# A change to a kernel

A Trainium2 kernel in raw Bass. Each change is traced through the code before it is run; then its result is given, and at the end why.

## The inputs

From the reference program:

~~~python
D_MODEL = 1024
BATCH = 1
SEQ = 512
DEPTH = 2
HEAD_DIM = 64
A_HEADS = 8
B_HEADS = 4
DILATED_CONFIGS = ((128, 1), (512, 4), (2048, 16))
MAX_WINDOW = 2048
Q_BLOCK = 128
A_WIDTH = A_HEADS * HEAD_DIM
B_QK_WIDTH = B_HEADS * 2 * HEAD_DIM
B_V_WIDTH = B_HEADS * 2 * HEAD_DIM
ATTN_IN = 3 * A_WIDTH + 2 * B_QK_WIDTH + B_V_WIDTH
ATTN_OUT = A_WIDTH + B_V_WIDTH
ATTN_SPLITS = (A_WIDTH, 2 * A_WIDTH, 3 * A_WIDTH, 3 * A_WIDTH + B_QK_WIDTH, 3 * A_WIDTH + 2 * B_QK_WIDTH)
LRU_WIDTH = D_MODEL
LRU_BLOCKS = 8
LRU_BLOCK_WIDTH = LRU_WIDTH // LRU_BLOCKS
LRU_C = 8.0
REC_CONV = 4
FFN_DIM = 3 * D_MODEL
FFN_CONV = 3
N_EVEN = (DEPTH + 1) // 2
N_ODD = DEPTH // 2
NORM_EPS = 1e-6
NEG_INF = -1e30
CHUNK = 64
A_HEADS_2 = 4
A_W = A_HEADS_2 * HEAD_DIM
A_LEFT_CHUNKS = 8
A_MAX_REL = 128
B_Q_LORA = 256
B_KV_LORA = 128
B_NOPE = 64
B_ROPE = 32
B_V = 64
ROPE_THETA = 10000.0
C_HEADS = 4
C_W = C_HEADS * HEAD_DIM
FORGET_BIAS_MEAN = 3.0
CONV_CH = 256
CONV_K = 31
N_BRANCH = 4
def setup_inputs(seed=0):
    out = dict(first_inputs(seed))
    for name, value in second_inputs(seed + 1).items():
        if name != "x":
            out[name + "_2"] = value
    return out
def setup_inputs(seed=0):
    import zlib
    import numpy as np
    out = dict(_drawn_inputs(seed))
    spreads = {}
    factors = {'a_q_norm': 8.0,
     'a_k_norm': 8.0,
     'b_q_norm': 3.624,
     'b_k_norm': 3.981,
     'b_sub_norm': 3.399,
     'b_lam_q1': 8.0,
     'rec_norm': 4.439,
     'rec_gate_a_b': 8.0,
     'rec_gate_x_b': 8.0,
     'ffn_conv_b': 4.51,
     'b_gate_2': 8.0,
     'rel_bias_2': 5.346,
     'g_q_lat_2': 8.0,
     'g_kv_lat_2': 8.0,
     'b_dw_2': 4.952,
     'g_conv_ln_2': 9.099,
     'b_conv_ln_2': 26.928,
     'b_forget_2': 34.472,
     'g_ffn_2': 2.755}
    for name, (base, spread) in spreads.items():
        noise = np.random.default_rng([zlib.crc32(name.encode()), seed]).standard_normal(out[name].shape)
        drawn = base * np.exp(spread * noise) if base else spread * noise
        out[name] = __import__('jax').numpy.asarray(drawn.astype(out[name].dtype))
    for name, factor in factors.items():
        out[name] = (out[name] * factor).astype(out[name].dtype)
    return out
~~~

## The kernel

This version passes the check below. Parts that the changes do not touch are left out, as marked.

~~~python
import math
from contextlib import ExitStack
import numpy as np
import concourse.bass as bass
from concourse import mybir
F32 = mybir.dt.float32
F32R = mybir.dt.float32r
I32 = mybir.dt.int32
ALU = mybir.AluOpType
ACT = mybir.ActivationFunctionType
P = 128
S = 512
NB = 4
# ... lines 14 to 24 left out
    def tick(self, *events, by=1):
        self.n += by
        for event in events:
            self.at[event] = self.n
        return self.sem, by
class Blank:
    def then_inc(self, sem, by):
        pass
    def wait_ge(self, sem, value):
        pass
# ... lines 35 to 41 left out
    def wait_ge(self, signal, event=None):
        value = signal.n if event is None else signal.at[event] if self.counted else signal.at.get(event, 0)
        if self.seen.get(signal, 0) < value:
            self.seen[signal] = value
            self.on.wait_ge(signal.sem, value)
# ... lines 47 to 62 left out
def fixed_tables():
# ... lines 64 to 71 left out
    rope = np.zeros((P, 4), np.float32)
    j = np.arange(16, dtype=np.float32)
    inv = (np.float32(1.0) / (np.float32(10000.0) ** (j / np.float32(16)))).astype(np.float32)
    rope[64:128, 0] = np.tile(inv, 4)
# ... lines 76 to 88 left out
def program(nc, x_in, small_in, fixed_in, heads_in, rel_in, pos_in, out):
    lay, nsmall = small_layout()
    ctx = ExitStack()
    with ctx:
# ... lines 93 to 99 left out
        scratch = nc.dram_tensor("forget", [4, S], F32).ap()
        fgt = sb("fgt", [P, 6, 16])
        tiny = sb("tiny", [P, 256])
        hT = sb("hT", [P, 8, S])
# ... lines 104 to 114 left out
        tmp = sb("tmp", [P, 10, S])
# ... lines 116 to 122 left out
        banks = [ctx.enter_context(nc.psum_tensor(f"ps{i}", [P, S], F32)) for i in range(8)]
# ... lines 124 to 128 left out
        one1024, one256, one128, one1 = (ones[:, i, :] for i in range(4))
        eps = tiny[:, 0:1]
# ... lines 131 to 150 left out
        mean = signal("mean")
        score, turned, mixed = signal("score"), signal("turned"), signal("mixed")
        w_high = signal("w_high")
        high = signal("high")
        squared, rooted = signal("squared"), signal("rooted")
# ... lines 156 to 166 left out
        vec = signal("vec")
# ... lines 168 to 173 left out
        xr = [hi_lo(xs, k) for k in range(8)]
# ... lines 175 to 188 left out
        def mat(name, layer, c0, kn=8, segs=None, lead=()):
            return [(name, (layer,) + lead, P * k, segs or [(c0, c0 + P)]) for k in range(kn)]
# ... lines 191 to 193 left out
        for c in range(8):
            y["first", c] = (hid[:, 8 * (c // 4) + c % 4, :], hid[:, 8 * (c // 4) + 4 + c % 4, :])
        for layer in range(2):
            for c, pair in enumerate([(hid[:, 0, :], hid[:, 2, :]), (hid[:, 1, :], hid[:, 3, :]), hi_lo(hid, 12),
# ... lines 198 to 200 left out
        def attention_steps(stage, units, beside, behind=None):
            n_blocks = NB * units
            steps, later = [], []
            late = None
            for n in range(n_blocks + LAG):
                due, later = later[:1], later[1:]
                if n < n_blocks:
# ... lines 208 to 215 stand in the diff
                        steps.append(("mix", late))
                        later += ends_of(stage, late)
                        late = None
                    steps.append(("unturn", n - LAG))
                    if (n - LAG) % NB == NB - 1:
                        late = (n - LAG) // NB
                steps += (behind or {}).get(n, [])
            if late is not None:
                steps.append(("mix", late))
                later += ends_of(stage, late)
            for i, stage_ in enumerate(later):
                steps += beside.get(n_blocks + LAG + i, [])
# ... lines 228 to 241 stand in the diff
            return [("vb", (half, i, j)) for i in range(2) for j in range(2)]
        def behind_next(p, after):
# ... lines 244 to 250 stand in the diff
        parts0 += [[f] for f in unit_steps(6)] + behind_next(6, unit_steps(7))
        beside0 = {}
        for i, part in enumerate(parts0):
            beside0.setdefault(0 if i < 2 else i - 1 if i < 6 else i - 2, []).extend(part)
# ... lines 255 to 264 stand in the diff
        def qk_ready(n):
            return pairs.index((n // 4, n % 4 // 2)), n % 2
# ... lines 267 to 290 stand in the diff
            return [2 * u % 4, (2 * u + 1) % 4] if u < 4 else [u % 4]
        def blocks_of(u):
            return range(NB * u, NB * u + NB)
        tslots = [btab[:, 0, :], btab[:, 1, :], tmp[:, 8, :], tmp[:, 9, :]]
        def rel_table(k):
            return tmp[:, 1 + k, :]
        rec_banks = (0, 1, 2, 3, 6, 7, 4, 5)
# ... lines 298 to 304 left out
        def tensor(T):
            pe = T.on
            free = [None] * 8
            ring = {"banks": [5, 6, 7], "i": -1}
            def next_bank(key):
                ring["i"] = (ring["i"] + 1) % len(ring["banks"])
                bank_of[key] = ring["banks"][ring["i"]]
                return bank_of[key]
# ... lines 313 to 319 stand in the diff
                    if key not in place:
                        put(key, P, specs[k], (group, k0))
                    slab, at = place[key]
                    wh = w_hi[:, slab % NPAIR, at:at + P]
                    wl = w_lo[:, slab % NPAIR, at:at + P]
                    rh, rl = rhs[k]
                    T.wait_ge(w_low, slab)
                    operand(k)
                    if k == 0:
                        wait_bank(bank)
                    pe.matmul(banks[bank][:], wh, rh, start=(k == 0), stop=False)
                    pe.matmul(banks[bank][:], wh, rl, start=False, stop=False)
                    last = pe.matmul(banks[bank][:], wl, rh, start=False, stop=(k == len(specs) - 1))
# ... lines 333 to 338 stand in the diff
                t.then_inc(*mean.tick(event))
            def x_chunk(m):
                return lambda k: T.wait_ge(low, ("x", m, k))
            def root(m):
                T.wait_ge(summed, (m, 7))
                T.wait_ge(ready, "ones")
                wait_bank(7)
                sum_over(7, ("root", m), one1024, [tmp[:, 0, :]])
                free[7] = (rooted, ("root", m))
            def root_by_token(m):
                T.wait_ge(inverse, ("root", m))
                wait_bank(7)
                for b in range(NB):
                    t = pe.matmul(banks[7][:, b:b + 1], rt[0:1, P * b:P * b + P], ones[0:1, 3, 0:1], start=True, stop=True)
                t.then_inc(*mean.tick(("by_token", m)))
# ... lines 354 to 377 left out
            def scores(stage, n, lanes):
                i = n % NB
                w = P * (i + 1)
                for part in range(len(lanes[0])):
                    for k, mats in enumerate(lanes):
                        q, kk = mats[part]
                        first, last = part == 0, part == len(mats) - 1
# ... lines 385 to 390 left out
            def turn(stage, n):
                i, lam_ = n % NB, is_lam(stage, n // NB)
                for k in range(1 if lam_ else 2):
                    bk = turn_bank(stage, n, k)
                    T.wait_ge(weight, (stage, n, k))
                    T.wait_ge(l_common, "common")
                    wait_bank(bk)
# ... lines 398 to 448 left out
            def qk_turn(p):
# ... lines 450 to 465 left out
            pe.matmul(banks[7][:, 0:2], one1, lp, start=True, stop=True).then_inc(*mean.tick("lam"))
# ... lines 467 to 470 left out
            t.then_inc(*mean.tick("tokens"))
# ... lines 472 to 477 left out
            def y_first(k):
                T.wait_ge(low, ("y", "first", k))
            def out_first(o, k0, k1):
                linear(out_banks[o], ("attn_out", o), mat("attn_w_out", 0, P * o), [y["first", c] for c in range(8)],
                       y_first, k0, k1)
            for what, a in steps0:
# ... lines 484 to 492 left out
                elif what == "score":
                    u = a // NB
                    q, k_ = (u, 4 + u) if u < 4 else (4 + u, 8 + u)
                    if a % NB == 0:
# ... lines 497 to 499 left out
                    scores("first", a, [[(att[64 * h:64 * h + 64, q, :], att[64 * h:64 * h + 64, k_, :])] for h in range(2)])
                elif what == "turn":
                    turn("first", a)
                elif what == "mix":
                    if a < 4:
                        mix("first", a, lambda j, k: att[:, 16 + j, 128 * a + 64 * k:128 * a + 64 * k + 64],
                            lambda j: T.wait_ge(moved if j % 2 else vec, ("va", j)))
                    else:
# ... lines 508 to 531 stand in the diff
                        linear(bank, ("down", L, part, o), mat("ffn_w_down", L, P * o, 24)[12 * part:12 * part + 12],
                               [hi_lo(hid, k) for k in range(12)],
                               lambda k: T.wait_ge(low, ("hid", L, 12 * part + k)))
                        free[bank] = (resid, ("down", L, part, o))
            network(0, 1)
            def rec_0(c):
                bg, bx = 2 * (c % 2), 2 * (c % 2) + 1
                linear(bg, ("rec_g", c), mat("rec_w_in", 0, P * c), xr, x_chunk(2))
                free[bg] = (act, ("rec_g", c))
                if c == 0:
                    root(2)
                linear(bx, ("rec_x", c), mat("rec_w_in", 0, 1024 + P * c), xr, x_chunk(2))
                free[bx] = (taps, ("rec", c))
            def rec_1(c):
                pair = hi_lo(hid, 8 + c % 2)
                for bank, name, gate in ((4, "rec_a", "rec_gate_a_w"), (5, "rec_i", "rec_gate_x_w")):
                    linear(bank, (name, c), [(gate, (0, c), 0, [(0, P)])], [pair], lambda k: T.wait_ge(low, ("rec_x", c)))
                    free[bank] = (act, (name, c))
            def rec_out(o, k0, k1):
                linear(rec_banks[o], ("rec_out", o), mat("rec_w_out", 0, P * o),
                       [(hid[:, c, :], hid[:, 8 + c, :]) for c in range(8)],
                       lambda k: T.wait_ge(pool, ("rec_y", k)), k0, k1)
# ... lines 554 to 564 left out
            def hybrid(L):
                m = 4 + 2 * L
                va_segs = [(512, 768), (1696, 1952)]
                def plain(key, c0=0, segs=None):
                    bk = next_bank(key)
                    linear(bk, key, mat("w_in_2", L, c0, segs=segs), xr, x_chunk(m))
                    return bk
                def c_head(n, c0):
                    bk = plain(("c_head", L, n), c0)
                    free[bk] = (scaled, ("c_head", L, n))
                def gated(n, c):
# ... lines 576 to 589 left out
                for what, a in steps2:
                    if what == "latent":
                        bk = plain(("latent", L, a), (768, 896, 1024)[a])
                        free[bk] = (scaled, ("latent", L, a))
                    elif what == "latent_norms":
                        for which, (lhs, parts) in enumerate(((one256, (0, 1)), (one128, (2,)))):
                            bk = next_bank(("latent_norm", L, which))
                            for n in parts:
                                T.wait_ge(squared, ("latent", L, n))
                            wait_bank(bk)
                            sum_over(bk, ("latent", L, which), lhs, [att[:, 11 + n, :] for n in parts])
                            free[bk] = (rooted, ("latent", L, which))
                    elif what == "rope":
                        bk = plain(("rope", L), segs=[(1952, 1956), 60, (1152, 1184), (1168, 1184), (1152, 1168)])
                        free[bk] = (vec, ("rope", L))
                    elif what == "b_key":
                        bk = next_bank(("b_key", L, a))
# ... lines 607 to 609 left out
                    elif what == "b_query":
                        q0 = 96 * a
                        bk = next_bank(("b_query", L, a))
# ... lines 613 to 616 left out
                    elif what == "b_values":
# ... lines 618 to 624 left out
                        for half in range(2):
                            bk = next_bank(("b_values", L, half))
                            wait_bank(bk)
# ... lines 628 to 638 left out
                    elif what == "d_input":
                        c, half = a
                        bk = plain(("d", L, c, half), (1956, 2212)[half] + P * c)
# ... lines 642 to 648 left out
                    elif what == "conv_var":
                        for c in range(2):
                            T.wait_ge(squared, ("conv", L, c))
# ... lines 652 to 658 left out
                    elif what == "score":
                        u, c = a // NB, a // NB % 2
                        lanes = []
                        for k in range(2):
                            o = 64 * k
                            if u < 2:
                                if a % NB == 0:
                                    T.wait_ge(scaled, ("c_head", L, c))
                                    T.wait_ge(scaled, ("c_head", L, 2 + c))
                                lanes.append([(att[o:o + 64, c, :], att[o:o + 64, 2 + c, :])])
                            elif u < 4:
                                h = 2 * c + k
                                if a % NB == 0:
                                    T.wait_ge(moved, ("b_query", L, h))
                                    T.wait_ge(vec, ("b_query", L, h))
                                    T.wait_ge(moved if h % 2 else vec, ("b_key", L, h))
                                    T.wait_ge(moved if h else vec, ("rope_key", L, h))
                                lanes.append([(att[0:96, 8 + h, :], att[0:96, 12 + h, :])])
                            else:
                                p0 = 64 * k + 32 * c
                                if a % NB == 0:
                                    T.wait_ge(scaled, ("c_head", L, 4 + c))
                                    T.wait_ge(scaled, ("c_head", L, 6 + c))
# ... lines 682 to 687 left out
                    elif what == "mix":
                        u, c = a, a % 2
                        if u in (2, 3):
                            mix(L, u, lambda j, k: att[:, 20 + j // 2, 256 * (j % 2) + 128 * c + 64 * k:
                                                       256 * (j % 2) + 128 * c + 64 * k + 64],
                                lambda j: T.wait_ge(moved if j // 2 else vec, ("b_values", L, j // 2)))
# ... lines 694 to 704 left out
                for part in range(2):
# ... lines 706 to 711 left out
                    for o in range(8):
                        bank = (0, 1, 2, 3)[o % 4]
                        linear(bank, ("down2", L, part, o), mat("w_down_2", L, P * o, 32)[16 * part:16 * part + 16],
                               [hi_lo(hid, k) for k in range(16)],
                               lambda k: T.wait_ge(low, ("hid2", L, 16 * part + k)))
# ... lines 717 to 720 left out
        def scalar(A):
            ac = A.on
            high_done = {"n": 0}
            def slab_high(n):
# ... lines 725 to 727 left out
                ac.activation(w_hi[:, n % NPAIR, :], raw[:, n % NRAW, :], ACT.Copy).then_inc(*w_high.tick(n))
# ... lines 729 to 733 left out
            def unit_weights(group, i):
                while high_done["n"] < opens[group, 0][i] + NPAIR:
                    slab_high(high_done["n"])
                    high_done["n"] += 1
            def square_chunk(m, c):
                gname, g0 = gains[m]
                if m == 0:
                    A.wait_ge(l_x[c // 2], "x")
                    A.wait_ge(l_small, "small")
                else:
                    A.wait_ge(resid, ("chunk", m, c))
                if gname:
                    ac.activation(xr[c][0], hT[:, c, :], ACT.Identity, scale=col(gname, g0 + c)).then_inc(
# ... lines 747 to 753 stand in the diff
                else:
                    if c > 2:
                        A.wait_ge(summed, (m, c - 2))
                    ac.activation(tmp[:, 1 + c % 2, :], hT[:, c, :], ACT.Square).then_inc(*squared.tick(("x", m, c)))
            def root(m):
                A.wait_ge(mean, ("root", m))
                A.wait_ge(ready, "ones")
                if m > 1:
                    A.wait_ge(inverse, ("root", m - 1))
                ac.activation(tmp[:, 3, :], banks[7][:], ACT.Sqrt, bias=eps, scale=1.0).then_inc(*rooted.tick(("root", m)))
            def copy(dst, src, event, scale=1.0):
                ac.activation(dst, src, ACT.Copy, scale=scale).then_inc(*moved.tick(event))
            def take_high(dst, src, event):
                ac.activation(dst, src, ACT.Copy).then_inc(*high.tick(event))
# ... lines 768 to 783 left out
            ac.dma_start(small[:], small_in).then_inc(*l_small.tick("small", by=16))
            for q in range(4):
                ac.dma_start(hT[:, 2 * q:2 * q + 2, :], x_in[:, 2 * q:2 * q + 2, :]).then_inc(*l_x[q].tick("x", by=16))
            ac.dma_start(common[:], fixed_in).then_inc(*l_common.tick("common", by=16))
            ac.dma_start(rp[64:128, :].bitcast(I32), pos_in.broadcast_to([64, S])).then_inc(*l_pos.tick("pos", by=16))
# ... lines 789 to 793 left out
            def qk(p, i, j):
# ... lines 795 to 801 left out
                ac.activation(tmp[:, 4 + i, :], banks[pair_banks[p][i]][:], ACT.Square).then_inc(*squared.tick(("qk", p, i)))
            def qk_root(p):
                A.wait_ge(vec, ("qk_mean", p))
                ac.activation(head_sum[p % 2], head_sum[p % 2], ACT.Sqrt).then_inc(*rooted.tick(("qk", p)))
            def qk_turn(p):
# ... lines 807 to 811 left out
            def values_out(group, event, bank0, dst):
                for b in (1, 3):
                    A.wait_ge(product, (group, "block", b))
                    copy(dst(b), banks[bank0 + b][:], event + (b,), scale=rtok[:, b:b + 1])
            weights("va")
            A.wait_ge(mean, "lam")
            ac.activation(le, banks[7][:, 0:2], ACT.Exp).then_inc(*act.tick("lam"))
            A.wait_ge(mean, "tokens")
            A.wait_ge(ready, "ones")
            ac.activation(rtok, banks[4][:, 0:NB], ACT.Sqrt, bias=eps, scale=1.0).then_inc(*rooted.tick("tokens"))
# ... lines 822 to 830 left out
            for what, a in steps0:
# ... lines 832 to 845 left out
                elif what == "score":
                    rise("first", a)
                elif what == "unturn":
                    unturn("first", a, [0])
                elif what == "mix":
                    A.wait_ge(mixed, ("first", a))
                    if a < 4:
                        take_high(y["first", a][0], banks[4][:], ("y", "first", a))
                    else:
                        if a > 4:
                            A.wait_ge(mean, ("sub", a - 1))
                        ac.activation(tmp[:, 1, :], banks[4][:], ACT.Square).then_inc(*squared.tick(("sub", a)))
                elif what == "submean":
                    A.wait_ge(mean, ("sub", a))
                    if a > 4:
                        A.wait_ge(low, ("y", "first", a - 1))
                    ac.activation(tmp[:, 2, :], banks[7][:], ACT.Sqrt, bias=eps,
                                  scale=1.0).then_inc(*rooted.tick(("sub", a)))
                elif what == "subnorm":
                    A.wait_ge(vec, ("subnorm", a))
                    take_high(y["first", a][0], tmp[:, 2, :], ("y", "first", a))
                elif what == "out":
                    weights(("attn_out", a[0]), a[1])
            for o in range(8):
                weights(("attn_out", o), 7 if o < 6 else 0)
                if o:
# ... lines 872 to 874 left out
            ac.activation(s2, s2, ACT.Exp, scale=-1.0).then_inc(*act.tick("softplus"))
            def network(L, m):
                bc = lay["ffn_conv_b"][0] + 48 * L
                wc = lay["ffn_conv_w"][0] + 144 * L
                for part in range(2):
                    for c in range(12 * part, 12 * part + 12):
                        for half in range(2):
# ... lines 882 to 885 left out
                            A.wait_ge(scaled, ("up", L, c, half))
                            if c >= 3:
                                A.wait_ge(low, ("hid", L, c - 3))
                            ac.activation(tmp[:, 4 + j % 6, :], banks[j % 6][:], ACT.Identity,
                                          bias=small[:, bc + ch:bc + ch + 1],
# ... lines 891 to 893 left out
                        A.wait_ge(taps, ("up", L, c, 0))
                        ac.activation(g, g, ACT.Gelu_apprx_tanh).then_inc(*act.tick(("gelu", L, c)))
# ... lines 896 to 906 left out
            def rec_0(c):
# ... lines 908 to 913 left out
                ac.activation(att[:, c, :], banks[bg][:], ACT.Gelu_apprx_tanh).then_inc(*act.tick(("rec_g", c)))
# ... lines 915 to 921 left out
            def rec_1(c):
# ... lines 923 to 928 left out
                ac.activation(r, banks[4][:], ACT.Tanh, bias=hb[:, c:c + 1], scale=0.5).then_inc(*act.tick(("rec_a", c)))
                A.wait_ge(product, ("rec_i", c))
                ac.activation(gi, banks[5][:], ACT.Tanh, bias=hb[:, 8 + c:9 + c], scale=0.5).then_inc(*act.tick(("rec_i", c)))
                A.wait_ge(vec, "softplus")
                A.wait_ge(act, ("rec_a", c))
                ac.activation(r, r, ACT.Tanh, bias=sp8[:, c:c + 1], scale=sp8[:, c:c + 1]).then_inc(*act.tick(("rec_t", c)))
                A.wait_ge(act, ("rec_t", c))
                ac.activation(u, r, ACT.Sqrt).then_inc(*act.tick(("rec_u", c)))
# ... lines 937 to 955 left out
            ac.activation(rp[64:128, :], tmp[64:128, 4, :], ACT.Sin).then_inc(*act.tick("rope"))
            def hybrid(L):
                m = 4 + 2 * L
                def gated(n, c, i):
# ... lines 960 to 964 left out
                    ac.activation(tmp[:, 6 + i % 2, :], banks[bank_of["gate", L, n, c]][:], ACT.Sigmoid,
                                  bias=col("b_gate", 32 * L + 8 * n + c)).then_inc(*act.tick(("gate", L, n, c)))
# ... lines 967 to 973 left out
                for what, a in steps2:
                    if what == "latent":
                        weights(("latent", L, a))
                        A.wait_ge(scaled, ("latent", L, a))
                        ac.activation(att[:, 11 + a, :], att[:, 8 + a, :], ACT.Square).then_inc(*squared.tick(("latent", L, a)))
                    elif what == "latent_norms":
                        for which in range(2):
                            A.wait_ge(mean, ("latent", L, which))
                            ac.activation(tmp[:, 4 + which, :], banks[bank_of["latent_norm", L, which]][:], ACT.Sqrt,
                                          bias=eps, scale=1.0).then_inc(*rooted.tick(("latent", L, which)))
# ... lines 984 to 992 left out
                    elif what == "b_key":
                        weights(("b_key", L, a))
                        if a % 2:
                            A.wait_ge(product, ("b_key", L, a))
                            copy(att[0:64, 12 + a, :], banks[bank_of["b_key", L, a]][0:64, :], ("b_key", L, a))
                    elif what == "b_values":
                        weights(("b_values", L))
                        A.wait_ge(product, ("b_values", L, 1))
                        copy(att[:, 21, :], banks[bank_of["b_values", L, 1]][:], ("b_values", L, 1))
                    elif what == "b_query":
                        weights(("b_query", L, a))
                        A.wait_ge(product, ("b_query", L, a))
                        copy(att[0:64, 8 + a, :], banks[bank_of["b_query", L, a]][0:64, :], ("b_query", L, a))
                    elif what == "d_input":
                        c, half = a
                        weights(("d", L, c, half))
                        if half:
                            A.wait_ge(scaled, ("d", L, c))
                            ac.activation(tmp[:, 8 + c, :], banks[bank_of["d", L, c, 1]][:], ACT.Tanh, scale=0.5).then_inc(
# ... lines 1012 to 1016 left out
                    elif what == "conv_var":
                        for c in range(2):
                            A.wait_ge(vec, ("centred", L, c))
                            ac.activation(tmp[:, 1 + c, :], dcon[:, c, :], ACT.Square).then_inc(*squared.tick(("conv", L, c)))
                    elif what == "conv_norm":
                        A.wait_ge(mean, ("conv_var", L))
                        ac.activation(tmp[:, 4, :], banks[0][:], ACT.Sqrt, bias=eps, scale=1.0).then_inc(
# ... lines 1024 to 1032 left out
                    elif what == "forget" and a == "f2":
                        A.wait_ge(vec, ("f1", L))
                        ac.activation(fgt[:, 2, :], fgt[:, 2, :], ACT.Exp, scale=-1.0).then_inc(*act.tick(("f2", L)))
                    elif what == "tap" and a[0] == 1 and a[1]:
# ... lines 1037 to 1041 left out
                        ac.activation(z, uu[:, c, 0:S - n], ACT.Copy, scale=col("w_dw", 62 * L + 31 * c + 30 - n)).then_inc(
# ... lines 1043 to 1060 left out
                for part in range(2):
                    for c in range(16 * part, 16 * part + 16):
# ... lines 1063 to 1067 left out
                        ac.activation(b, b, ACT.Square).then_inc(*act.tick(("up2", L, c)))
# ... lines 1069 to 1081 left out
            for c in range(8):
                A.wait_ge(vec, ("final", c))
                ac.dma_start(out[:, c, :], tmp[:, 1 + c, :]).then_inc(*l_out[c].tick("out", by=16))
            for c in range(8):
                A.wait_ge(l_out[c], "out")
        def vector(V):
            ve = V.on
            def chain(t):
                t.then_inc(*step.tick())
# ... lines 1091 to 1093 left out
            def chunk(m, c):
                gname, g0 = gains[m]
                hi, lo = xr[c]
                if m == 0 and c % 2:
                    V.wait_ge(l_x[c // 2], "x")
                    if c > 2:
                        V.wait_ge(summed, (m, c - 2))
                    chain(ve.tensor_tensor(tmp[:, 1 + c % 2, :], hT[:, c, :], hT[:, c, :], ALU.mult))
                    mine = True
                else:
                    mine = False
                if gname:
# ... lines 1106 to 1112 stand in the diff
                        V.wait_ge(squared, ("x", m, c))
                    if c > 1:
                        V.wait_ge(summed, (m, c - 1))
                    else:
                        V.wait_ge(squared, ("x", m, 0))
                    ve.tensor_tensor(tmp[:, 0, :], tmp[:, 0, :], tmp[:, 1 + c % 2, :], ALU.add).then_inc(
                        *summed.tick((m, c)))
            def residual(bank, o, event, m, before, emit=True):
# ... lines 1121 to 1123 left out
                ve.tensor_tensor(hT[:, o, :], banks[bank][:], hT[:, o, :], ALU.add).then_inc(*resid.tick(event, ("chunk", m, o)))
                last_sum[o] = event
            last_sum = [None] * 8
            def root(m):
                V.wait_ge(rooted, ("root", m))
                ve.reciprocal(rt[:], tmp[:, 3, :]).then_inc(*inverse.tick(("root", m)))
            def scale(bank, group, m, event):
                V.wait_ge(product, group)
                V.wait_ge(inverse, ("root", m))
                ve.tensor_tensor(banks[bank][:], banks[bank][:], rt[:], ALU.mult).then_inc(*scaled.tick(event))
            def by_token(m, last_use):
                V.wait_ge(mean, ("by_token", m))
                for event in last_use:
                    V.wait_ge(moved, event)
                ve.tensor_copy(rtok, banks[7][:, 0:NB]).then_inc(*vec.tick(("by_token", m)))
            def values_out(group, event, bank0, dst):
                for b in (0, 2):
                    V.wait_ge(product, (group, "block", b))
                    ve.tensor_scalar(dst(b), banks[bank0 + b][:], rtok[:, b:b + 1], None, ALU.mult).then_inc(
                        *vec.tick(event + (b,)))
            def minimum(stage, n, tables, wait_tables):
                w = P * (n % NB + 1)
                for k in range(2):
# ... lines 1147 to 1153 left out
                    elif stage == 0:
                        V.wait_ge(turned, ("first", 31, 0))
# ... lines 1156 to 1205 left out
            def qk(p, i, j):
# ... lines 1207 to 1210 left out
                V.wait_ge(squared, ("qk", p, i))
# ... lines 1212 to 1219 left out
            def qk_norm(p):
                r = head_sum[p % 2]
                V.wait_ge(rooted, ("qk", p))
# ... lines 1223 to 1231 left out
            def qk_turn(p):
# ... lines 1233 to 1236 left out
                ve.tensor_scalar(att[:, 4 * kind + 2 * half + 1, :], banks[pair_banks[p][1]][:], g, None, ALU.mult).then_inc(
                    *vec.tick(("qk", p, 1)))
            V.wait_ge(rooted, "tokens")
            ve.tensor_scalar(etok, banks[4][:, 0:NB], EPS, EPS, ALU.add, ALU.mult).then_inc(*vec.tick("etok"))
            ve.reciprocal(rtok, rtok).then_inc(*vec.tick(("by_token", 0)))
# ... lines 1242 to 1250 left out
            for what, a in steps0:
# ... lines 1252 to 1257 left out
                elif what == "vb":
                    half, i, j = a
                    if j:
                        V.wait_ge(moved, ("vb", half, i))
                        ve.tensor_scalar(att[:, 21 + 2 * i, 256 * half:256 * half + 256], banks[vb_banks[half, i]][:, 256:512],
                                         rtok[:, 2 * i + 1:2 * i + 2], None, ALU.mult).then_inc(*vec.tick(("vb", half, i)))
                elif what == "score":
                    u = a // NB
                    slots = first_slot(u)
                    tables = [tslots[slots[0]], tslots[slots[-1]]]
                    minimum("first", a, tables, lambda k: V.wait_ge(l_table[slots[k % len(slots)]], ("first", u)))
                elif what == "weigh":
                    weigh("first", a)
                elif what == "unturn":
                    if a < 16:
                        unturn("first", a, 1)
# ... lines 1274 to 1283 stand in the diff
                    take_low(y["first", a], b, ("y", "first", a))
            for o in range(8):
                residual(out_banks[o], o, ("attn", o), 1, ("attn_out", o))
                chunk(1, o)
            def log1p_exp_neg(dst, e_in, x2, r):
                chain(ve.tensor_scalar(r, e_in, 2.0, None, ALU.add))
                V.wait_ge(step)
                chain(ve.reciprocal(r, r))
                V.wait_ge(step)
                chain(ve.tensor_tensor(r, e_in, r, ALU.mult))
                V.wait_ge(step)
                chain(ve.tensor_tensor(x2, r, r, ALU.mult))
                V.wait_ge(step)
                chain(ve.tensor_scalar(dst, x2, LOG1P[8], None, ALU.mult))
# ... lines 1298 to 1316 left out
            def network(L, m):
                wc = lay["ffn_conv_w"][0] + 144 * L
                for part in range(2):
                    for c in range(12 * part, 12 * part + 12):
                        for half in range(2):
# ... lines 1322 to 1326 left out
                            V.wait_ge(act, ("up", L, c, half))
# ... lines 1328 to 1331 left out
                            ve.scalar_tensor_tensor(
                                out=b[:, 2:S], in0=ps[:, 0:S - 2], scalar=small[:, wc + 3 * ch:wc + 3 * ch + 1],
                                in1=b[:, 2:S], op0=ALU.mult, op1=ALU.add).then_inc(*taps.tick(("up", L, c, half)))
                        g, v = tmp[:, 4 + 2 * c % 6, :], tmp[:, 4 + (2 * c + 1) % 6, :]
                        V.wait_ge(act, ("gelu", L, c))
                        V.wait_ge(taps, ("up", L, c, 1))
# ... lines 1338 to 1344 left out
            def rec_0(c):
# ... lines 1346 to 1356 left out
                ve.scalar_tensor_tensor(out=xc[:, 3:S], in0=ps[:, 0:S - 3], scalar=col("rec_conv_w", 4 * c),
                                        in1=xc[:, 3:S], op0=ALU.mult, op1=ALU.add).then_inc(*taps.tick(("rec", c)))
# ... lines 1359 to 1423 left out
            def hybrid(L):
                m = 4 + 2 * L
                def c_head(n):
                    V.wait_ge(product, ("c_head", L, n))
                    V.wait_ge(inverse, ("root", m))
                    ve.scalar_tensor_tensor(out=att[:, n, :], in0=banks[bank_of["c_head", L, n]][:],
                                            scalar=-0.125 if n % 4 < 2 else 1.0, in1=rt[:], op0=ALU.mult,
                                            op1=ALU.mult).then_inc(*scaled.tick(("c_head", L, n)))
# ... lines 1432 to 1438 left out
                def gated(n, c, i):
# ... lines 1440 to 1462 left out
                for what, a in steps2:
                    if what == "latent":
                        V.wait_ge(product, ("latent", L, a))
                        ve.tensor_tensor(att[:, 8 + a, :], banks[bank_of["latent", L, a]][:], rt[:], ALU.mult).then_inc(
                            *scaled.tick(("latent", L, a)))
# ... lines 1468 to 1480 left out
                    elif what == "rope":
                        bk = bank_of["rope", L]
                        scale(bk, ("rope", L), m, ("rope", L))
                        V.wait_ge(scaled, ("rope", L))
                        ve.tensor_scalar(fx, banks[bk][0:4, :], b_forget, None, ALU.add).then_inc(*vec.tick(("forget", L)))
# ... lines 1486 to 1489 left out
                            ve.tensor_copy(att[0:64, 12 + a, :], banks[bank_of["b_key", L, a]][0:64, :]).then_inc(
                                *vec.tick(("b_key", L, a)))
                    elif what == "b_values":
                        V.wait_ge(product, ("b_values", L, 0))
                        ve.tensor_copy(att[:, 20, :], banks[bank_of["b_values", L, 0]][:]).then_inc(*vec.tick(("b_values", L, 0)))
# ... lines 1495 to 1785 left out
        for engine in (tensor, scalar, vector, gpsimd, sync):
# ... lines 1787 to 1844 left out
    for i, at, width, (name, lead, k0, segs) in pieces:
# ... lines 1846 to 1857 left out
~~~

## The check

Each version is built for the chip and then run in the instruction-level simulator with its race detector on. The run must end, and the outputs must be finite and agree with the reference within bounds. A version can fail by a data race, a semaphore race, a deadlock, NaN or inf, wrong values, a read of memory that it has not written, or a refusal by the build. The simulator fills memory that was never written with NaN and refuses most reads of bytes that still belong to an earlier tile. The race detector takes semaphore waits and drains, with what follows from them, as order. Queue order serves between TensorE's matmuls and transposes, except in the row-tile case below; on another engine it does not order a compute instruction's write after an earlier compute instruction's read, whatever the distance. It also counts as data races, when nothing orders them, two engines on one PSUM bank and 32-partition quadrant, reads included; two matmuls from different row tiles of one tiling mode into one bank and quadrant; and two Pool instructions in which different Q7 cores both read or both write the same 16 partitions, the cores being counted from each operand's start partition. A wait on an engine's compute instruction covers its earlier compute instructions. Most reads of SBUF or PSUM bytes last written under another tensor's name are refused, padding included.

## Change 1, to the kernel above

~~~diff
--- before.py
+++ after.py
@@ -208,8 +208,8 @@
                     steps.append(("score", n))
                 if 0 <= n - 1 < n_blocks:
                     steps.append(("weigh", n - 1))
+                steps += beside.get(n, [])
                 steps += due
-                steps += beside.get(n, [])
                 if n >= LAG:
                     steps.append(("turn", n - LAG))
                     if late is not None:
@@ -228,14 +228,14 @@
                 steps.append(stage_)
             return steps
         def ends_of(stage, u):
-            return [("submean", u), ("subnorm", u)] if stage == "first" and u >= 4 else []
+            return [("submean", u), ("subrec", u), ("subnorm", u)] if stage == "first" and u >= 4 else []
         def is_lam(stage, u):
             return stage == "first" and u >= 4
         def turn_bank(stage, n, k):
-            return 2 + ((k + n) % 2 if is_lam(stage, n // NB) else k)
+            return 2 + k
         pairs = [(0, 0), (1, 0), (0, 1), (1, 1), (2, 0), (3, 0), (2, 1), (3, 1)]
-        pair_banks = [((5, 6), (7, 5), (6, 7))[p % 3] for p in range(8)]
-        vb_banks = {(0, 0): 5, (0, 1): 6, (1, 0): 6, (1, 1): 5}
+        pair_banks = [(5, 6), (7, 2)] + [((5, 6), (7, 5), (6, 7))[p % 3] for p in range(6)]
+        vb_banks = {(0, 0): 7, (0, 1): 6, (1, 0): 5, (1, 1): 6}
         def unit_steps(p):
             return [("qk", (p, i, j)) for i in range(2) for j in range(2)]
         def vb_steps(half):
@@ -244,7 +244,8 @@
             return [[after[0], ("qk_root", p), ("qk_norm", p)], [after[1], ("qk_turn", p)], [after[2]], [after[3]]]
         before0 = unit_steps(0)
         for p in range(2):
-            before0 += [f for part in behind_next(p, unit_steps(p + 1)) for f in part]
+            after = unit_steps(p + 1)
+            before0 += after[:1] + [("qk_root", p), ("qk_norm", p)] + after[1:] + [("qk_turn", p)]
         parts0 = []
         for p, after in ((2, unit_steps(3)), (3, unit_steps(4)), (4, unit_steps(5)), (5, vb_steps(0))):
             parts0 += behind_next(p, after)
@@ -255,10 +256,11 @@
         last_vb = vb_steps(1)
         beside0[22] = [last_vb[0], ("qk_root", 7), ("qk_norm", 7)]
         beside0[23] = [("qk_turn", 7), last_vb[1]]
-        beside0[25], beside0[26] = last_vb[2:3], last_vb[3:]
-        out_banks = (5, 6, 0, 1, 2, 3, 4, 7)
-        early0 = {27: [(0, 0, 4)], 28: [(1, 0, 4)], 29: [(0, 4, 5), (1, 4, 5)], 30: [(0, 5, 6), (1, 5, 6)], 32: [(2, 0, 4)],
-                  33: [(3, 0, 4), (0, 6, 7), (1, 6, 7)], 34: [(2, 4, 7), (3, 4, 7)], 35: [(4, 0, 7), (5, 0, 7)]}
+        beside0[24], beside0[25] = last_vb[2:3], last_vb[3:]
+        out_banks = (5, 6, 7, 0, 1, 2, 4, 3)
+        early0 = {26: [(0, 0, 4)], 27: [(1, 0, 4)], 28: [(0, 4, 5), (1, 4, 5)], 29: [(2, 0, 5)],
+                  30: [(0, 5, 6), (1, 5, 6), (2, 5, 6)], 32: [(3, 0, 5)], 33: [(4, 0, 5)],
+                  34: [(0, 6, 7), (1, 6, 7), (2, 6, 7), (3, 5, 7), (4, 5, 7)], 35: [(5, 0, 7)], 36: [(7, 0, 7)]}
         for n, v in early0.items():
             beside0[n] = [("out", a) for a in v]
         steps0 = attention_steps("first", 8, beside0)
@@ -267,24 +269,24 @@
         forget = ["gather"] + [None] * 5 + ["f0", "f1", "f2", "f3", "f4", "back"] + [None] * 5 + ["sums"]
         tap_list = [("tap", (c, n)) for n in range(31) for c in range(2)]
         c_heads = {4: 1184, 6: 1440, 5: 1312, 7: 1568}
-        beside2 = {0: [("latent", 0)], 1: [("latent", 1)], 2: [("latent", 2)], 3: [("latent_norms", 0), ("rope", 0)],
-                   4: [("latent_parts", 1), ("b_key", 0), ("b_key", 1)], 5: [("latent_parts", 0), ("b_values", 0)],
-                   6: [("b_query", 0), ("b_query", 1)], 7: [("b_key", 2), ("b_key", 3)], 8: [("b_query", 2), ("b_query", 3)],
-                   9: [("d_input", (0, 0))], 10: [("d_input", (0, 1))], 11: [("c_head", 4)], 12: [("c_head", 6)],
-                   13: [("d_input", (1, 0))], 14: [("d_input", (1, 1))], 15: [("c_head", 5)], 16: [("c_head", 7)],
-                   25: [("gated", (1, 0)), ("gated", (1, 1))]}
-        for c in range(8):
-            beside2[17 + c] = [("gated", (0, c))]
+        beside2 = {0: [("latent", 0), ("latent", 1)], 1: [("latent", 2)], 2: [("latent_norms", 0), ("rope", 0)],
+                   3: [("latent_parts", 1), ("d_input", (0, 0))], 4: [("latent_parts", 0), ("d_input", (0, 1))],
+                   5: [("b_key", 0), ("b_key", 1), ("b_values", 0), ("b_query", 0)],
+                   6: [("b_query", 1), ("b_key", 2), ("b_key", 3)], 7: [("d_input", (1, 0))], 8: [("d_input", (1, 1))],
+                   9: [("b_query", 2), ("b_query", 3)], 10: [("c_head", 4)], 11: [("c_head", 6)], 12: [("gated", (0, 0))],
+                   13: [("c_head", 5)], 14: [("c_head", 7)]}
+        for n, g in enumerate([(0, c) for c in range(1, 8)] + [(1, c) for c in range(4)]):
+            beside2[15 + n] = [("gated", g)]
         behind2 = {}
         for i, f in enumerate(forget):
             if f:
-                behind2.setdefault(8 + i * 8 // len(forget), []).append(("forget", f))
-        for i, f in enumerate(tap_list[:26]):
-            behind2.setdefault(16 + i * 10 // 26, []).append(f)
+                behind2.setdefault(4 + i * 8 // len(forget), []).append(("forget", f))
+        for i, f in enumerate(tap_list[:44]):
+            behind2.setdefault(10 + i * 16 // 44, []).append(f)
         steps2 = attention_steps("second", 6, beside2, behind2)
-        rest = tap_list[26:]
-        for i, (n, c) in enumerate([(1, c) for c in range(2, 8)] + [(2, c) for c in range(5)]):
-            steps2 += rest[max(0, 4 * i - 8):max(0, 4 * i - 4)] + [("gated", (n, c))]
+        rest = tap_list[44:]
+        for i, (n, c) in enumerate([(1, c) for c in range(4, 8)] + [(2, c) for c in range(5)]):
+            steps2 += rest[2 * i:2 * i + 2] + [("gated", (n, c))]
         steps2 += [("conv_mean", 0), ("gated", (2, 5)), ("conv_var", 0), ("gated", (2, 6)), ("conv_norm", 0), ("gated", (2, 7)),
                    ("conv_out", 0)]
         def first_slot(u):
@@ -313,7 +315,7 @@
             def wait_bank(bank):
                 if free[bank] is not None:
                     T.wait_ge(*free[bank])
-            def linear(bank, group, specs, rhs, operand, k0=0, k1=None):
+            def linear(bank, group, specs, rhs, operand, k0=0, k1=None, between=None):
                 k1 = len(specs) if k1 is None else k1
                 for k in range(k0, k1):
                     key = (group, k)
@@ -333,6 +335,8 @@
                     done = ([group] if k == len(specs) - 1 else []) + ([("slab", slab)] if key in closes else [])
                     if done:
                         last.then_inc(*product.tick(*done))
+                    if between:
+                        between(k)
             def sum_over(bank, event, lhs, rhs):
                 for i, r in enumerate(rhs):
                     t = pe.matmul(banks[bank][:], lhs, r, start=(i == 0), stop=(i == len(rhs) - 1))
@@ -508,24 +512,35 @@
                         mix("first", a, lambda j, k: att[:, 20 + j, 128 * (a - 4):128 * (a - 4) + 128],
                             lambda j: T.wait_ge(vec, ("vb", (a - 4) // 2, j // 2)))
                 elif what == "submean":
-                    bk = 7
+                    bk = 3
                     T.wait_ge(squared, ("sub", a))
                     wait_bank(bk)
                     sum_over(bk, ("sub", a), one128, [tmp[:, 1, :]])
                     free[bk] = (rooted, ("sub", a))
                 elif what == "out":
                     out_first(*a)
-            for c, o in enumerate(range(8)):
-                out_first(o, 7 if o < 6 else 0, 8)
+            for o in range(8):
+                out_first(o, 0 if o == 6 else 7, 8)
                 free[out_banks[o]] = (resid, ("attn", o))
+            def square_sum(k):
+                for c in [k - 1] if 0 < k < 7 else [6, 7] if k else []:
+                    T.wait_ge(squared, ("x", 1, c))
+                    if c == 0:
+                        wait_bank(7)
+                    t = pe.matmul(banks[7][:], one1024, tmp[:, c % 3, :], start=(c == 0), stop=(c == 7))
+                    t.then_inc(*mean.tick(*([("square", c)] + ([("root", 1)] if c == 7 else []))))
+                if k == 7:
+                    free[7] = (rooted, ("root", 1))
             def network(L, m):
                 for part in range(2):
                     for c in range(12 * part, 12 * part + 12):
                         for half in range(2):
                             bank = (2 * c + half) % 6
-                            linear(bank, ("up", L, c, half), mat("ffn_w_up", L, P * (c + 24 * half)), xr, x_chunk(m))
+                            first = c == 0 and half == 0
+                            linear(bank, ("up", L, c, half), mat("ffn_w_up", L, P * (c + 24 * half)), xr, x_chunk(m),
+                                   between=square_sum if first and m == 1 else None)
                             free[bank] = (taps, ("up", L, c, half))
-                            if c == 0 and half == 0:
+                            if first and m != 1:
                                 root(m)
                     for o in range(8):
                         bank = (0, 1, 2, 3)[o % 4]
@@ -747,7 +762,10 @@
                         *high.tick(("x", m, c)))
                 if m == 0 and c % 2:
                     return
-                if c == 0:
+                if m == 1:
+                    A.wait_ge(mean, ("square", c - 3) if c > 2 else "tokens")
+                    ac.activation(tmp[:, c % 3, :], hT[:, c, :], ACT.Square).then_inc(*squared.tick(("x", m, c)))
+                elif c == 0:
                     if m:
                         A.wait_ge(mean, ("root", m - 1) if m > 1 else "tokens")
                     ac.activation(tmp[:, 0, :], hT[:, c, :], ACT.Square).then_inc(*squared.tick(("x", m, c)))
@@ -1106,7 +1124,7 @@
                     V.wait_ge(high, ("x", m, c))
                     ve.scalar_tensor_tensor(out=lo, in0=hT[:, c, :], scalar=col(gname, g0 + c), in1=hi.bitcast(F32),
                                             op0=ALU.mult, op1=ALU.subtract).then_inc(*low.tick(("x", m, c)))
-                if c:
+                if c and m != 1:
                     if mine:
                         V.wait_ge(step)
                     else:
@@ -1274,10 +1292,12 @@
                 elif what == "mix":
                     if a < 4:
                         take_low(y["first", a], banks[4][:], ("y", "first", a))
+                elif what == "subrec":
+                    V.wait_ge(rooted, ("sub", a))
+                    chain(ve.reciprocal(tmp[:, 2, 0:256], tmp[:, 2, 0:256]))
                 elif what == "subnorm":
                     b = tmp[:, 2, :]
-                    V.wait_ge(rooted, ("sub", a))
-                    chain(ve.reciprocal(b, b))
+                    chain(ve.reciprocal(b[:, 256:S], b[:, 256:S]))
                     V.wait_ge(step)
                     ve.scalar_tensor_tensor(out=b, in0=banks[4][:], scalar=gs, in1=b, op0=ALU.mult, op1=ALU.mult).then_inc(
                         *vec.tick(("subnorm", a)))
~~~

### Trace

1. Hunks, in order.
- `attention_steps`: `beside` now precedes `due`.
- `ends_of` gains `subrec`; `turn_bank` is `2 + k`; `pair_banks[1]` is (7, 2); `vb_banks` change.
- `before0`: `qk_turn` of p moves after all of unit p+1.
- `vb` tail moves to 24, 25; `out_banks` and `early0` are new, up to key 36.
- `beside2`, `behind2`, `steps2`: second-layer work moves earlier.
- `linear` gains `between`.
- `submean` uses bank 3. The last `out_first` loop starts at 7 except for o == 6. `square_sum` puts the m == 1 sums on TensorE in bank 7.
- Scalar `square_chunk` for m == 1 writes `tmp[:, c % 3, :]` after a wait on `mean`.
- Vector drops its adds for m == 1.
- The reciprocal splits over `subrec` and `subnorm`.

2. Step clock. LAG is on a line left out. With `early0` key 36 reached only through `n_blocks + LAG + i`, i at most 2, and `out(5)` in bank 2 at 35 after the last turn, LAG = 3 fits. The loop then runs n = 0..34. Unit u has its last turn at 4u+6, mix at 4u+7, `submean` 4u+8, `subrec` 4u+9, `subnorm` 4u+10. Unit 5 has `subnorm` at 30 and unit 6 at 34. Unit 7 is mixed after the loop, with its three ends at 35, 36 and 37.

3. Banks of the early output. Could `out(5)` in bank 2 at 35 be overwritten by a turn? `turn(31)` is at 34, and `linear` does `wait_bank(bank)` at k == 0. Bank 3: `out(7)` at 36 follows `submean` 7 at 35, with `free[bk] = (rooted, ("sub", a))`. Lam units turn only k = 0, in bank 2, so bank 3 is free for `submean`. Banks 0 and 1 begin at 32 and 33, after the last score at 31. No partial sum is overwritten.

4. `pair_banks` and `vb_banks`. Unit 1 in (7, 2) overlaps neither unit 0 nor unit 2, both (5, 6), and unit 2 begins after `qk_turn` 0. `vb(0,0)` in 7 follows pair 4; `vb(0,1)` in 6 follows `qk_turn` 5; `vb(1,0)` in 5 follows pair 6; `vb(1,1)` in 6 follows `qk_turn` 7. The inner `qk_turn` lines are left out; nothing printed conflicts.

5. `subrec`. Vector waits `rooted` for the sub event, chains columns 0:256, later chains 256:S, then `V.wait_ge(step)` takes the newest count, which covers both halves. The reader comes after that wait.

6. `square_sum` arithmetic. k = 0 gives no chunk, k = 1..6 gives c = 0..5, k = 7 gives 6 and 7. Each chunk appears once, start at 0 and stop at 7; `("root", 1)` ticks on the last. Bank 7 is waited through `free[7] = (resid, ("attn", 2))`. The slot c % 3 is rewritten only after `("square", c - 3)`. First uses: `tmp[:, 1, :]` was read by the unit 7 sum, which Scalar waited on in `submean`. `tmp[:, 2, :]` was read by Vector's `take_low`, which precedes the residual that Scalar waits for through `resid`. The data side closes.

7. Second layer. Gates (0, 0) at 12 follow the unit 1 mix at 11; (1, 0) at 22 follows the unit 3 mix at 19. Taps: 44 + 9·2 = 62 = 31·2. Gates: 12 within the steps, 9 in the loop, then 3, which is 24. Taps start at 10, after `d_input` (1, 1) at 8. The slots inside `gated` and `tap` are partly left out.

8. Can the new Scalar wait on TensorE be met? For c = 3, Scalar waits `("square", 0)`. TensorE issues that at k = 1 of the first `up` product, after all of `for o in range(8): out_first(...)`. Scalar also feeds TensorE: `w_hi` is written by Scalar in `slab_high`, and TensorE waits `w_low`. The Scalar loop is `for o in range(8): weights(("attn_out", o), 7 if o < 6 else 0)` then `if o:` and three lines left out. The chunk calls must stand there or behind the loop; the residual order and the shape `if o:` suggest chunk o-1 in each turn. On that reading chunk 3 stands in the turn of o = 4, before the `weights` calls for 5 and 6.

9. What TensorE still needs there: pieces (4,7), (5,7), all eight of output 6, (7,7), then `up` k = 0, 1: thirteen pieces. They are in place only if Scalar's earlier calls ran that far ahead. The two-level buffer allows `NPAIR` slabs and the look-ahead printed in `unit_weights` is `opens[group, 0][i] + NPAIR`. Without a look-ahead of several slabs, Scalar waits for TensorE's square and TensorE waits for Scalar's slab. `NPAIR`, the slab width and the body of `weights` are left out.

10. Also, the Scalar line still passes k0 = 0 for o = 7, while TensorE now does `out_first(7, 7, 8)`. Pieces 0..6 of output 7 were already converted by step 36, so this call names old slabs. A slab opened by (7,7) would be reached only by look-ahead or by the later `up` calls, which stand behind the squares. This narrows step 9 further.

11. If `weights` does look ahead by `NPAIR`, does the earlier order hold? At step 34 `beside` now comes before `due`, so Scalar does the weights of (0,6), (1,6), (2,6), (3,5..6), (4,5..6) before `subnorm` of unit 6. Converting slab n + NPAIR - 1 into its slot needs slab n - 1 finished by TensorE, as `w_hi` is indexed `slab % NPAIR`. If a slab opens after (0,6) within these seven pieces, slab n - 1 contains (0,6).

12. TensorE's (0,6) product waits `low ("y", "first", 6)`. That needs Scalar's `take_high` in `subnorm` 6, which is later in Scalar's own stream at step 34. Scalar would wait for TensorE's slab and TensorE for Scalar's `take_high`. With four pieces per slab, seven pieces always cross such a boundary. Step 30 has the same shape for y5 with (0,5), (1,5), (2,5). Before the change `subnorm` came a step earlier and ahead of `beside`, so this edge was not there.

13. Both cycles pull against each other: a long look-ahead removes step 9 but feeds step 12, a short one the reverse. Only a width and depth that suit both escape; those constants are not printed. The Trainium skill says a kernel-level hang usually indicates an unsatisfiable set of dependencies or semaphore waits (Debugging Trainium Hangs), which is what either cycle would be.

14. Weighing: data order, banks and slots closed where printed. Left is the weight stream on Scalar against the new `mean` wait and the `beside`/`due` swap. The forecast is a deadlock, met first at step 30 or 34 of the first attention, or else at chunk 3 of the squares. A pass would rest on the slab constants; the riskiest access would then be the `tmp[:, c % 3, :]` rewrite, closed by `A.wait_ge(mean, ("square", c - 3) ...)`.

Verdict before the run: it deadlocks (chance of passing: 39 in 100).

### Result

The version failed with a data race.

~~~text
PsumBankConflict: PSUM bank conflict (core 0): Activation READ(ps7) and the earlier DVE READ(ps7) both use PSUM bank 7, partitions 0-31, and nothing orders them: the earlier instruction is DVE instruction #308 and engine Activation is only synchronized with DVE instructions through #302.
Prior Instruction I-5232 : DVE TensorScalarPtr wait:S[turned]>=53 out=[dt.float32@att_set+7680:[[16384, 128], [1, 512]]] in=[dt.float32@ps7_set:[[512, 128], [1, 512]], dt.float32@small_set+11:[[737, 128], [1, 1]]] op0=AluOpType.mult reverse0=False op1=AluOpType.bypass reverse1=False apply_transpose=False is_tensor_scalar_addr=False is_scalar_tensor_tensor=False is_tensor_tensor_scan=False negate_second_output=False  update:S[vec]++1
Current Instruction I-1389 : ACT Activation wait:S[mean]>=3 out=[dt.float32@tmp_set+1024:[[5120, 128], [1, 512]]] in=[dt.float32@ps7_set:[[512, 128], [1, 512]], dt.float32@tiny_set:[[256, 128], [1, 1]], 1, 0] func=ActivationFunctionType.Sqrt  update:S[rooted]++1
~~~

## Trying a fix

The message sets a Scalar Sqrt, which waits for `mean` at 3 and writes `tmp_set+1024`, that is `tmp[:, 2, :]`, against DVE instruction #308, which reads `ps7` and writes `att_set+7680`. Slot 15 is `4 * kind + 2 * half + 1` for pair 7, whose second bank is 7. The counts "lam" and "tokens" come first, so `mean` 3 is the sum of unit 4. TensorE now writes that sum with `bk = 3`, but Scalar's `submean` branch still reads `banks[7][:]`. That is a stale bank, and Scalar's wait does not cover DVE instruction #308, which reads it. The change's line `bk = 3` set it off. Scalar must read the bank that TensorE filled. Returning TensorE to 7 would clash with output 2, which accumulates there. No other printed reader of this sum names bank 7.

~~~diff
--- before.py
+++ after.py
@@ -878,5 +878,5 @@
                     if a > 4:
                         A.wait_ge(low, ("y", "first", a - 1))
-                    ac.activation(tmp[:, 2, :], banks[7][:], ACT.Sqrt, bias=eps,
+                    ac.activation(tmp[:, 2, :], banks[3][:], ACT.Sqrt, bias=eps,
                                   scale=1.0).then_inc(*rooted.tick(("sub", a)))
                 elif what == "subnorm":
~~~

Scalar's wait on `mean` now covers the writer of bank 3, and `free[bk] = (rooted, ("sub", a))` holds the next sum and output 7 back until the read ends. Lam units turn only in bank 2. No count changes. The remaining risk is what the early stop hid: Scalar's wait for `("square", c - 3)` beside the weight stream, and the earlier work of the second layer, whose slot uses are partly left out. Chance of passing: 77 in 100.

The patched version passed the check.

The run confirms the one-line repair; the patched version was not run on a chip. The patch cures the fault: Scalar reads the bank that TensorE filled and that its `mean` wait guards. It adds no wait and gives up no part of the change. The pass also shows that the weight stream and the second layer, which the early stop had hidden, hold in this check. That "lam" and "tokens" are the only earlier counts of `mean` rests on left-out lines.

## Why change 1 failed

The deciding rule, in the check and on the Trainium skill's PSUM page, is that two engines on one bank and quadrant conflict, reads included. Before the change the sum stood in bank 7 too: TensorE's `wait_bank(bk)` came before the product, and Scalar's wait on `("sub", a)` passed that order on to the read.

On a chip the old code harms: Sqrt takes another product's data instead of the sub-norm mean, whatever the timing. The same page adds that overlapping ScalarE and VectorE reads raise `PSUM_COLLISION` and mostly return wrong data.

The trace in hindsight. Step 3 went wrong. It took `submean` to bank 3 as complete by checking TensorE's side, such as `free[bk] = (rooted, ("sub", a))`, and never visited the consumer, a printed Scalar line that no hunk touches. Searching for readers of `("sub", a)` would have shown the mismatch. Step 4's closing "nothing printed conflicts" is false too: it followed the products placed in bank 7 and missed that reader. Step 14's "data order, banks and slots closed where printed" repeats both errors, and the riskiest access it names, the `tmp[:, c % 3, :]` rewrite, is not the one that failed.

Steps 9 to 14 forecast a deadlock. The patched version changes only the bank number and passes, so neither cycle exists: Scalar's weight order is the same there. Step 12's "four pieces per slab" was assumed, and "always cross" rested on it. Step 2's LAG = 3 was assumed as well. With the three ends of unit 7 and a last `early0` key of 36, LAG = 2 likely fits better; `subnorm` of units 5 and 6 then stands at 29 and 33, ahead of the pieces at 30 and 34 that step 12 feared. Step 10 reads `weights(("attn_out", o), 7 if o < 6 else 0)` correctly, but its conclusion that this narrows step 9 fell with the forecast.

To carry over. When a change moves a product to another PSUM bank, look up every reader that waits on its completion event, on every engine, and check that each one names the new bank; a literal such as `banks[7][:]` does not follow a renamed `bk`.
